# A change to a kernel

A Trainium2 kernel in raw Bass. Each change is traced through the code before it is run; then its result is given, and at the end why.

## The inputs

From the reference program:

~~~python
D_MODEL = 1024
BATCH = 1
SEQ = 256
DEPTH = 2
N_META = 16
BLOCK = 128
PAD = BLOCK - N_META
ROPE_THETA = 10000.0
NORM_EPS = 1e-6
MASK_VALUE = -1e30
MLA_HEADS = 8
MLA_Q_LORA = 256
MLA_KV_LORA = 128
MLA_NOPE = 64
MLA_ROPE = 32
MLA_V = 64
MLA_QK = MLA_NOPE + MLA_ROPE
SB_HEADS = 8
SB_HEAD_DIM = 64
DIFF_HEADS = 4
DIFF_HEAD_DIM = 64
DIFF_V_DIM = 2 * DIFF_HEAD_DIM
N_BRANCHES = 3
MLA_OUT = MLA_HEADS * MLA_V
SB_OUT = SB_HEADS * SB_HEAD_DIM
DIFF_QK = DIFF_HEADS * 2 * DIFF_HEAD_DIM
DIFF_OUT = DIFF_HEADS * DIFF_V_DIM
BRANCH_WIDTH = MLA_OUT + SB_OUT + DIFF_OUT
D_FF = 4 * D_MODEL
IN_SIZES = (MLA_Q_LORA, MLA_KV_LORA, MLA_ROPE,
            SB_OUT, SB_OUT, SB_OUT,
            DIFF_QK, DIFF_QK, DIFF_OUT,
            N_BRANCHES * D_MODEL)
IN_COLS = sum(IN_SIZES)
MOBA_HEAD_DIM = 128
MOBA_HEADS = D_MODEL // (2 * MOBA_HEAD_DIM)
MOBA_BLOCK = 256
MOBA_TOPK = 3
MOBA_QBLOCK = 32
GLA_DV = 128
GLA_HEADS = D_MODEL // (2 * GLA_DV)
GLA_DK = GLA_DV // 2
def setup_inputs(seed=0):
    out = dict(first_inputs(seed))
    for name, value in second_inputs(seed + 1).items():
        if name != "x":
            out[name + "_2"] = value
    return out
def setup_inputs(seed=0):
    import zlib
    import numpy as np
    out = dict(_drawn_inputs(seed))
    spreads = {}
    factors = {'mla_cq_norm_g': 8.0,
     'mla_ckv_norm_g': 6.136,
     'mla_q_norm_g': 8.0,
     'mla_k_norm_g': 7.693,
     'diff_q_norm_g': 3.447,
     'diff_k_norm_g': 3.57,
     'diff_out_norm_g': 3.11,
     'gate_b': 6.011,
     'rpe_bias_2': 10.772,
     'ev_gk_b_2': 8.0,
     'ev_norm_2': 27.923,
     'od_a_log_2': 3.989,
     'od_norm_2': 34.313}
    for name, (base, spread) in spreads.items():
        noise = np.random.default_rng([zlib.crc32(name.encode()), seed]).standard_normal(out[name].shape)
        drawn = base * np.exp(spread * noise) if base else spread * noise
        out[name] = __import__('jax').numpy.asarray(drawn.astype(out[name].dtype))
    for name, factor in factors.items():
        out[name] = (out[name] * factor).astype(out[name].dtype)
    return out
~~~

## The kernel

This version passes the check below. Parts that the changes do not touch are left out, as marked.

~~~python
import math
from contextlib import contextmanager
import numpy as np
import concourse.bass as bass
from concourse import mybir
F32 = mybir.dt.float32
ALU = mybir.AluOpType
ACT = mybir.ActivationFunctionType
AX = mybir.AxisListType.X
P = 128
D = 1024
DC = D // P
SEQ = 256
META = 16
T = META + SEQ
DEPTH = 2
# ... lines 17 to 19 left out
TILES = [(0, META), (META, P), (META + P, P)]
# ... lines 21 to 26 left out
NE, TOPK, NG = 64, 6, 8
ROUTED_SCALE = 2.5
ALPHA = float((2 * DEPTH) ** 0.25)
CH = 64
WSLOT = 2048
BIG = 1e30
# ... lines 33 to 38 stand in the diff
    large = exact + (np.log(d / exact) / math.log(2048 / exact) * 16).astype(np.int32)
    return np.where(dist < exact, dist, np.minimum(large, 31))
# ... lines 41 to 47 left out
def shape_constants():
# ... lines 49 to 82 left out
    oh = np.zeros((P, 512))
    j = np.arange(SEQ)
# ... lines 85 to 91 stand in the diff
    at, out = 0, {}
    for n, w in parts:
        out[n] = (at, w)
        at += w
    return out, at
# ... lines 97 to 103 stand in the diff
         ("ln_ffn_b_2", 16), ("ev_gk_b_2", 2), ("ev_norm_2", 1), ("od_conv_w_2", 96), ("od_norm_2", 1), ("c_2", 8)]
COL_AT, COL_N = columns_of(COL_W)
# ... lines 106 to 112 left out
    for L in range(DEPTH):
# ... lines 114 to 134 left out
class Done:
    def __init__(self, nc, name, known):
        self.sem, self.n, self.known = nc.alloc_semaphore(name), 0, known.get(name, {})
        self.at, self.turns, self.loop = {}, {}, None
    def up(self, instruction, *what):
        instruction.then_inc(self.sem, 1)
        self.n += 1
        if what:
            self.at[what] = self.n
        return self.n
    def mark(self, *what):
        self.at[what] = self.n
    def of(self, *what):
        return self.known.get(what, 1)
# ... lines 149 to 151 left out
        what, i = self.loop
        return self.n + self.turns_of(*what) * i
    def turns_of(self, *what):
        return self.known.get(("turns",) + what, 1)
class Ring:
# ... lines 157 to 160 left out
    def landed(self, n):
        return self.ready[n % self.depth], 16 * (n // self.depth + 1)
def advance(steps, n):
    for _ in range(n):
        next(steps, None)
def run(steps):
    for _ in steps:
        pass
# ... lines 169 to 171 left out
def build(nc, io, out_ap, known):
    te, ve, ac, po, sp = nc.tensor, nc.vector, nc.scalar, nc.gpsimd, nc.sync
    sb = nc.alloc_sbuf_tensor
    PS = nc.alloc_psum_tensor("PS", [P, 8, 512], F32)
    CST, COLS, ROWS = sb("CST", [P, CONST_N], F32), sb("COLS", [P, COL_N], F32), sb("ROWS", [P, ROW_N], F32)
    RTR, GKW, RPE = sb("RTR", [P, DEPTH, DC, NE], F32), sb("GKW", [16, 256], F32), sb("RPE", [32, 4], F32)
    NTI = sb("NTI", [P, DEPTH], mybir.dt.int32)
    EIDI = sb("EIDI", [P, DEPTH, 4 + NOV], mybir.dt.int32)
    LAM = sb("LAM", [P, 8], F32)
    X, H = sb("X", [P, DC, T], F32), sb("H", [P, DC, T], F32)
    MODS = sb("MODS", [P, 6 + DEPTH * 48], F32)
    MOD = MODS[:, 6:].rearrange("p (l c) -> p l c", l=DEPTH)
# ... lines 184 to 196 stand in the diff
    stored = nc.alloc_semaphore("stored")
    EPOCHS = DEPTH + 1
    PES = [Done(nc, f"pe_done{e}", known) for e in range(EPOCHS)]
    VES = [Done(nc, f"ve_done{e}", known) for e in range(EPOCHS)]
    ACS = [Done(nc, f"ac_done{e}", known) for e in range(EPOCHS)]
    POS = Done(nc, "po_done", known)
# ... lines 203 to 215 left out
    def cst(name, parts=P):
        a, w = CONST_AT[name]
        return CST[0:parts, a:a + w]
# ... lines 219 to 227 left out
    S = SEQ
# ... lines 229 to 248 left out
    def gates(c, n=1):
# ... lines 250 to 269 left out
    E_LG, E_BC, E_KE, E_QE, E_KN = [area(14080 + 512 * j, 2, S) for j in range(5)]
# ... lines 271 to 287 left out
    class At:
        def __init__(self):
            self.at = 0
        def get(self, *dims):
            self.at += int(np.prod(dims))
            return area(self.at - int(np.prod(dims)), *dims)
    ar = At()
# ... lines 295 to 306 stand in the diff
    B_GU, B_X, B_D = 4, 5, (6, 7)
    def weights(L, e):
        return [io["experts"][L, e, which] for which in range(3)]
    def weights_at(L, e):
        return [io["experts"][L, bass.ds(e, 1), which].rearrange("o p w -> (o p) w") for which in range(3)]
    @contextmanager
    def repeat(engine, done, n, *what):
        before = done.n
        with engine.Fori(0, n) as i:
            done.loop = what, i
            yield i
            done.loop = None
        done.turns[what] = done.n - before
        if isinstance(n, int):
            done.n = before + n * done.turns[what]
    def tensor_program():
        PE, VE, AC = PES[0], VES[0], ACS[0]
        owed, turn, held = [[] for _ in range(8)], [0], []
# ... lines 325 to 327 left out
        def mm(out, lhsT, rhs, start=True, stop=True):
            return te.matmul(out, lhsT, rhs, start=start, stop=stop, skip_group_check=True)
        def transposed(out, src):
            n = src.shape[0]
            return te.matmul(out, src, ident[0:n, 0:n], start=True, stop=True, is_transpose=True, skip_group_check=True)
        def bank(what, *readers):
# ... lines 334 to 337 left out
            for done, label in owed[b]:
                te.wait_ge(done.sem, done.of(*label))
# ... lines 340 to 348 left out
        def used(n=None):
            dense_at[uses[0] - 1 if n is None else n] = (PES.index(PE), PE.n)
        def sum_k(out, lhs, rhs, more=True):
# ... lines 352 to 357 left out
        def feature_steps(what, src, kc, width, n_slots, readers):
            for s in range(n_slots):
                n, slot = uses[0], take(kc, 256)
                for j in range(2):
                    label = what + (2 * s + j,)
# ... lines 363 to 368 left out
        def token_steps(what, src, kc, tiles, n_slots, readers, step=256):
            for s in range(n_slots):
                use, slot = uses[0], take(kc, step)
                for t, (t0, n) in enumerate(tiles):
                    label = what + (s, t)
# ... lines 374 to 691 left out
        def odd_mixer():
# ... lines 693 to 708 left out
            def by_head(what, t, lhs, rhs, readers):
                for q in range(2):
                    label = (what, t, q)
# ... lines 712 to 790 left out
        def moe_layer(L):
            ring = experts[L]
            n = [0]
            def expert(k, w):
                n[0] += 1
                te.wait_ge(*ring.landed(n[0] - 1))
# ... lines 797 to 817 left out
            for bk in (4, 5):
                for done, label in owed[bk]:
                    te.wait_ge(done.sem, done.of(*label))
# ... lines 821 to 824 left out
                PE.up(m, "shared gate up", L, bk)
            for b in range(8):
# ... lines 827 to 832 stand in the diff
                for t in range(2):
                    m = sum_k(PS[:, 2 * t + q, :], [M_EX[:, 1, k, t * P:(t + 1) * P] for k in range(2)],
                              [slot[:, k, 512 * q:512 * q + 512] for k in range(2)])
# ... lines 836 to 844 stand in the diff
                    w = [slots(2 * g + e, DC, 256) for e in range(2)]
# ... lines 846 to 850 left out
            def down(slots, what):
                w = [slots(e, 2, D) for e in range(2)]
                for q in range(2):
                    for f in range(2):
                        for e in range(2):
# ... lines 856 to 872 stand in the diff
                    te.wait_ge(*ring.landed(first + j))
                    return ring.slot(first + j, k, w)
                return of
            def landed_in(first, i):
                def of(j, k, w):
                    sem, count = ring.landed(first + j)
# ... lines 879 to 920 stand in the diff
        def moe_end(L):
# ... lines 922 to 928 stand in the diff
                    for e in range(2):
                        m = mm(PS[e * CAP:(e + 1) * CAP, B_D[q], :], M_HB[:, f, e * CAP:(e + 1) * CAP],
                               w[e][:, f, 512 * q:512 * q + 512], start=f == 0, stop=f == 1)
                PE.up(m, "last down", L, q)
            for q in range(2):
                te.wait_ge(VE.sem, VE.of("last ye", L, q))
                for t in range(2):
                    m = mm(PS[:, 2 * t + q, :], M_PWT[:, t, :], M_YE[:, q, :], start=False, stop=False)
                PE.up(m, "summed", L, q)
            for b in range(8):
                owed[b] = []
            te.wait_ge(VE.sem, VE.of("y", L, 0))
            te.wait_ge(AC.sem, AC.of("y", L, 1))
            te.wait_ge(VE.sem, VE.of("y", L, 2))
            te.wait_ge(AC.sem, AC.of("y", L, 3))
            for c in range(DC):
                o = bank(("yt", L, c), VE)
                for t in range(2):
                    m = transposed(o[:, t * P:(t + 1) * P], M_Y[:, t, c * P:(c + 1) * P])
                PE.up(m, "yt", L, c)
            layer_norm(("ffn ln", L))
        te.wait_ge(first_loads, 64)
        te.wait_ge(VE.sem, VE.of("acc zeroed"))
        for L in range(DEPTH):
            first_layer(L)
        te.wait_ge(VE.sem, VE.of("ff2 ends", DEPTH - 1))
        ada_sum(PS[:, 0, 0:6], ("last ada sums",))
        te.wait_ge(VE.sem, VE.of("modulations"))
        te.wait_ge(later_loads, 64)
        even_mixer()
        moe_layer(0)
        PE, VE, AC = PES[1], VES[1], ACS[1]
        moe_end(0)
        odd_mixer()
        moe_layer(1)
        PE, VE, AC = PES[2], VES[2], ACS[2]
        moe_end(1)
    def vector_program():
        PE, VE, AC = PES[0], VES[0], ACS[0]
        def own():
            ve.wait_ge(VE.sem, VE.so_far())
# ... lines 970 to 987 left out
        def norm_rope(what, TMt, gain, d, nope, cos, sin, work, L):
# ... lines 989 to 999 left out
            x1, x2 = TMt[:, :, :, nope:nope + hf], TMt[:, :, :, nope + hf:d]
# ... lines 1001 to 1032 left out
        def ada_chunks(s, turn):
            sem, count = ada_landed[s], turn
# ... lines 1035 to 1169 left out
                ve.wait_ge(AC.sem, AC.of("gates", L, br))
# ... lines 1171 to 1482 left out
        def moe_layer(L):
# ... lines 1484 to 1527 left out
            own()
            VE.up(ve.tensor_tensor(M_WT, M_WT, sm.broadcast_to([P, 2, NE]), ALU.mult))
# ... lines 1530 to 1536 stand in the diff
            own()
# ... lines 1538 to 1543 stand in the diff
                VE.up(ve.tensor_scalar(M_FROM, M_CNT, float(q * CAP), None, ALU.is_gt))
                own()
                VE.up(ve.tensor_tensor(M_XE, M_XE, M_FROM, ALU.add))
# ... lines 1547 to 1549 left out
            VE.up(ve.tensor_scalar(M_EVEN, cst("entry")[:, 0:NOV:2], M_FROM[:, NE - 1:NE], None, ALU.is_lt))
# ... lines 1551 to 1553 left out
            VE.up(ve.tensor_scalar(M_NT[:, 1:2], M_NT[:, 0:1], 1.0, None, ALU.add))
            own()
# ... lines 1556 to 1565 stand in the diff
            ve.wait_ge(AC.sem, AC.of("shared sigmoid", L))
            VE.up(ve.tensor_tensor(ex, ex, gp, ALU.mult))
# ... lines 1568 to 1610 stand in the diff
                VE.up(ve.tensor_tensor(M_HM, M_HM, PS[:, B_GU, 256:512], ALU.mult), *what, "hidden")
                if before:
# ... lines 1613 to 1633 stand in the diff
            ve.wait_ge(PE.sem, PE.of("summed", L, 1))
            for t in range(2):
                VE.up(ve.tensor_copy(M_Y[:, t, 0:512], PS[:, 2 * t, :]), "y", L, 2 * t)
            for c in range(DC):
                VE.up(ve.tensor_scalar(X2[:, c, :], X2[:, c, :], ALPHA, None, ALU.mult))
            own()
            for c in range(DC):
                ve.wait_ge(PE.sem, PE.of("yt", L, c))
                VE.up(ve.scalar_tensor_tensor(X2[:, c, :], ps("yt", L, c)[:, 0:S], MOD[:, L, 40 + c:41 + c], X2[:, c, :], ALU.mult, ALU.add),
                      "yt", L, c)
            own()
            layer_norm(("ffn ln", L), lambda c: col("ln_ffn_g_2", 8 * L + c), lambda c: col("ln_ffn_b_2", 8 * L + c))
# ... lines 1646 to 1655 left out
        for L in range(DEPTH):
            first_layer(L)
        ve.wait_ge(PE.sem, PE.of("last ada sums"))
        VE.up(ada_out(PS[:, 0, 0:6], slice(96, 102)))
        own()
        for L in range(DEPTH):
# ... lines 1662 to 1666 left out
        own()
# ... lines 1668 to 1680 stand in the diff
        Copy, Exp, Ln, Square, Abs, Sigmoid = ACT.Copy, ACT.Exp, ACT.Ln, ACT.Square, ACT.Abs, ACT.Sigmoid
        def own():
            if AC.n:
                ac.wait_ge(AC.sem, AC.so_far())
        def act(dst, src, f, bias=0.0, scale=1.0):
            return ac.activation(dst, src, f, bias=bias, scale=scale)
# ... lines 1687 to 1689 left out
        def inverse_root(what, sums, width, n):
            ac.wait_ge(PE.sem, PE.of(*sums))
# ... lines 1692 to 1709 left out
        def norm_rope(what, TMt, d, work, L, between=iter(())):
# ... lines 1711 to 1804 left out
                    ac.wait_ge(VE.sem, VE.of("sb", L, h))
# ... lines 1806 to 1810 left out
                    ac.wait_ge(VE.sem, VE.of("sb", L, h, "logits"))
# ... lines 1812 to 1846 left out
            ac.wait_ge(PE.sem, PE.of(what, "sums"))
            AC.up(act(ST[:, 0:S], ps(what, "sums")[:, 0:S], Copy, scale=1.0 / D), what, "mean")
# ... lines 1849 to 1868 left out
        def even_mixer():
# ... lines 1870 to 1892 left out
            def gla():
# ... lines 1894 to 1902 left out
                last = E_BC.rearrange("p a (n c) -> p a n c", c=CH)[:, :, :, CH - 1]
# ... lines 1904 to 1982 left out
        def moe_layer(L):
            ac.wait_ge(PE.sem, PE.of("router", L))
            AC.up(act(M_SC, ps("router", L)[:, 0:2 * NE].rearrange("p (t e) -> p t e", t=2), Sigmoid), "router", L)
            for t in range(2):
# ... lines 1987 to 2012 stand in the diff
            turns = ac.value_load(NTI[0:1, L:L + 1], min_val=1, max_val=1 + NOV // 2)
            with repeat(ac, AC, turns, "more", L) as i:
                pair(("more", L), lambda done, label: done.of(*label) + done.turns_of("more", L) * i)
            ac.wait_ge(PE.sem, PE.of("before more", L) + PE.turns_of("more", L) * turns)
            ac.wait_ge(VE.sem, VE.of("before more", L) + VE.turns_of("more", L) * turns)
        def moe_end(L):
            ac.wait_ge(PE.sem, PE.of("summed", L, 1))
            for t in range(2):
                AC.up(act(M_Y[:, t, 512:1024], PS[:, 2 * t + 1, :], Copy), "y", L, 2 * t + 1)
            ac.preload_act_table_set("natural_log_exp_and_others")
            layer_norm(("ffn ln", L))
        cut = CONST_AT["mb_add"][0]
        ac.dma_start(X[:], io["xT"]).then_inc(first_loads, 16)
        ac.dma_start(COLS[:], io["cols"]).then_inc(first_loads, 16)
# ... lines 2027 to 2037 left out
        for L in range(DEPTH):
# ... lines 2039 to 2042 left out
        PE, VE, AC = PES[1], VES[1], ACS[1]
# ... lines 2044 to 2046 left out
        PE, VE, AC = PES[2], VES[2], ACS[2]
# ... lines 2048 to 2051 left out
    def gpsimd_program():
        PE, VE, AC = PES[0], VES[0], ACS[0]
        for L in range(DEPTH):
            if L:
                po.wait_ge(VE.sem, VE.of("ff2 ends", L - 1))
            POS.up(po.memset(QTM, 0.0))
            POS.up(po.memset(KTM, 0.0), "mla zeroed", L)
            po.wait_ge(PE.sem, PE.of("mla", L, MLA_H - 1, "out"))
            po.wait_ge(VE.sem, VE.of("attended a", L))
            POS.up(po.memset(DQ, 0.0))
            POS.up(po.memset(DK, 0.0), "diff zeroed", L)
        po.wait_ge(VE.sem, VE.of("even rb", 2))
        po.wait_ge(AC.sem, AC.of("even rb", 3))
        po.dma_start(skew, E_RB).then_inc(skew_stored, 16)
        po.wait_ge(skew_stored, 16)
        for h in range(4):
# ... lines 2068 to 2073 stand in the diff
            for n in range(loads[0], loads[0] + count):
                if n >= dense.depth:
                    epoch, use = dense_at.get(n - dense.depth, (0, 1))
                    sp.wait_ge(PES[epoch].sem, use)
                rows, columns = DENSE[n][3], DENSE[n][5]
                size = rows // P * columns
                sp.dma_start(WD[:, n % dense.depth, 0:size], io["dense"][n, :, 0:size]).then_inc(dense.ready[n % dense.depth], 16)
            loads[0] += count
        def ada_load(L, i, first):
            for s in range(ADA):
                sp.dma_start(WM[:, s], io["ada"][L, 3 * (first + i) + s]).then_inc(ada_landed[s], 16)
        def first_layer(L):
            VE = VES[0]
            load(38)
            for i in range(4):
                load(4)
                if i == 0:
                    sp.wait_ge(VE.sem, VE.of("h2", L))
                else:
                    sp.wait_ge(VE.sem, VE.of("ff1 ada", L) + VE.turns_of("ff1", L) * (i - 1))
                ada_load(L, i, 0)
            for i in range(4):
                load(4)
                if i == 0:
                    sp.wait_ge(VE.sem, VE.of("ff1 ends", L))
                else:
                    sp.wait_ge(VE.sem, VE.of("ff2 ada", L) + VE.turns_of("ff2", L) * (i - 1))
# ... lines 2101 to 2105 left out
        def moe_layer(L):
            PE, VE = PES[L], VES[L]
            ring = experts[L]
            def fill(n, src):
                sem, _ = ring.landed(n)
                sp.dma_start(WM[:, n % ring.depth], src).then_inc(sem, 16)
            def used(label, count=0):
                sp.wait_ge(PE.sem, PE.of(*label) + count)
# ... lines 2114 to 2120 left out
            fill(6, e[1][1])
            used(("shared gate up", L, 5))
# ... lines 2123 to 2132 stand in the diff
                after(("gu", 0))
                fill(n, of(0, 0))
                fill(n + 1, of(0, 1))
                after(("gu", 1))
                fill(n + 2, of(1, 0))
                fill(n + 3, of(1, 1))
# ... lines 2139 to 2150 stand in the diff
                return sp.value_load(EIDI[0:1, L, bass.ds(at, 1)], min_val=0, max_val=NE - 1)
# ... lines 2152 to 2162 stand in the diff
        even_mixer()
        sp.wait_ge(VES[0].sem, VES[0].of("modulations"))
        moe_layer(0)
        odd_mixer()
        sp.wait_ge(PES[1].sem, PES[1].of("kv", 1, 1))
        sp.wait_ge(VES[1].sem, VES[1].of("kv", 1, 1, 1))
        moe_layer(1)
        sp.wait_ge(stored, 16)
# ... lines 2171 to 2175 left out
    counts = {done.sem.name: {**done.at, **{("turns",) + what: n for what, n in done.turns.items()}}
# ... lines 2177 to 2181 left out
def kernel(**inputs):
    import concourse.bacc as bacc
    from concourse.bass_utils import run_bass_kernel_spmd
    get = {k: np.asarray(v) for k, v in inputs.items()}
# ... lines 2186 to 2190 left out
    tokens = np.concatenate([get["meta_tokens"], get["x"][0]], 0)
# ... lines 2192 to 2205 left out
    _, known = program({})
    nc, _ = program(known)
# ... lines 2208 to 2210 left out
~~~

## The check

Each version is built for the chip and then run in the instruction-level simulator with its race detector on. The run must end, and the outputs must be finite and agree with the reference within bounds. A version can fail by a data race, a semaphore race, a deadlock, NaN or inf, wrong values, a read of memory that it has not written, or a refusal by the build. The simulator fills memory that was never written with NaN and refuses most reads of bytes that still belong to an earlier tile.

## Change 1, to the kernel above

~~~diff
--- before.py
+++ after.py
@@ -33,6 +33,8 @@
 CAP = 64
 NOV = SEQ * TOPK // (CAP + 1) + 1
 NENT = NE + NOV
+STATIC = 6
+OUTSIDE = 512
 def rpe_bucket(dist):
     exact = 16
     d = np.maximum(dist, 1).astype(np.float32)
@@ -85,7 +87,8 @@
     oh[rpe_bucket(SEQ - 1 - j), j] = 1
     c["bucket_rev"] = oh
     c["before"] = i[:, None] < i[None]
-    c["iota64"] = np.broadcast_to(np.arange(CAP)[None], (P, CAP))
+    c["iota"] = np.broadcast_to(np.arange(SEQ)[None], (P, SEQ))
+    c["token"] = np.arange(P)[:, None] + np.array([[0, P]]) - OUTSIDE
     c["entry"] = np.broadcast_to(np.arange(NOV)[None], (P, NOV))
     return {n: np.asarray(v, np.float32) for n, v in c.items()}
 def columns_of(parts):
@@ -97,7 +100,7 @@
 CONST_W = [("ident", P), ("ones", P), ("causal_add", SW), ("strict_neg", SW), ("strict_add", SW), ("scan_keep", SW),
            ("mla_cos", 48), ("mla_sin", 48), ("df_cos", 96), ("df_sin", 96), ("mb_add", 384), ("cum", P),
            ("chunk_ones", P), ("strictT", P), ("levelT", 6 * P), ("gla_causalT", CH), ("gla_keep", SEQ),
-           ("bucket_rev", 512), ("before", P), ("iota64", CAP), ("entry", NOV)]
+           ("bucket_rev", 512), ("before", P), ("iota", SEQ), ("token", 2), ("entry", NOV)]
 CONST_AT, CONST_N = columns_of(CONST_W)
 COL_W = [("ln1_g", 16), ("mla_cq_norm_g", 4), ("mla_ckv_norm_g", 2), ("diff_out_norm_g", 2), ("gate_b", 48),
          ("ln2_g", 16), ("ada_b_2", 96), ("ln_mix_g_2", 16), ("ln_mix_b_2", 16), ("ln_ffn_g_2", 16),
@@ -184,13 +187,13 @@
     CA = sb("CA", [P, DC], F32)
     ST = sb("ST", [P, 512], F32)
     EPSC = sb("EPSC", [P, 4], F32)
-    ARENA_N = 19800
+    ARENA_N = 19608
     AR = sb("AR", [P, ARENA_N], F32)
     WD, WM = sb("wdense", [P, 4, WSLOT], F32), sb("wmoe", [P, 6, WSLOT], F32)
     first_loads, later_loads = nc.alloc_semaphore("first_loads"), nc.alloc_semaphore("later_loads")
     dense = Ring(WD, 4, [nc.alloc_semaphore(f"dense_landed{s}") for s in range(4)])
     experts = [Ring(WM, 6, [nc.alloc_semaphore(f"expert_landed{s}_{L}") for s in range(6)]) for L in range(DEPTH)]
-    tails = [[nc.alloc_semaphore(f"tail_landed{s}_{L}") for s in range(2)] for L in range(DEPTH)]
+    tails = [[nc.alloc_semaphore(f"tail_landed{s}_{L}") for s in (1, 2)] for L in range(DEPTH)]
     ADA = 3
     ada_landed = [nc.alloc_semaphore(f"ada_landed{s}") for s in range(ADA)]
     skew_stored, skew_loaded = nc.alloc_semaphore("skew_stored"), nc.alloc_semaphore("skew_loaded")
@@ -295,12 +298,17 @@
     M_SC, M_SE, M_WT = ar.get(2, NE), ar.get(2, 72), ar.get(2, NE)
     M_G8, M_GS, M_GM = ar.get(2, 8, 8), ar.get(2, 12), ar.get(2, 8)
     M_M8, M_RP, M_Y = ar.get(2, 8), ar.get(2, 72), ar.get(2, D)
-    M_RK, M_WA = ar.get(2, NENT + 4), ar.get(2, NENT + 4)
+    M_RK, M_WA = ar.get(2, NENT + 4), ar.get(2, NENT // 2 + 2, 3)
     M_SEL, M_CNT, M_XE = ar.get(2, NE), ar.get(NE), ar.get(NE)
     M_FROM, M_ONES = ar.get(NE), ar.get(NE)
     M_NT, M_EVEN = ar.get(2), ar.get(NOV // 2)
-    M_HT, M_EX, M_XG = ar.get(2, D), ar.get(2, 2, S), ar.get(DC, P)
-    M_PM, M_PW, M_PWT = ar.get(2, 2, CAP), ar.get(2, 2, CAP), ar.get(2, P)
+    M_HT, M_EX, M_XG, M_XT = ar.get(2, D), ar.get(2, 2, S), ar.get(DC, P), ar.get(D)
+    M_PM, M_PWT, M_IW = ar.get(2, 2, CAP), ar.get(2, P), ar.get(NENT // 2 + 2, 3)
+    M_IX = sb("IX", [P, 2], mybir.dt.uint32)
+    M_NUM = ar.get(SEQ)
+    tokens = [nc.dram_tensor(f"tokens{L}", (SEQ, D), F32, kind="Internal").ap() for L in range(DEPTH)]
+    tokens_stored = [nc.alloc_semaphore(f"tokens_stored{L}") for L in range(DEPTH)]
+    tokens_landed = [nc.alloc_semaphore(f"tokens_landed{L}") for L in range(DEPTH)]
     M_HB, M_YE, M_HM = ar.get(2, P), ar.get(2, 512), ar.get(256)
     M_MEM, M_ENT = ar.get(NOV, NE), ar.get(NOV)
     M_T1, M_FP, M_RP1, M_EID = ar.get(NOV, NE), ar.get(NE), ar.get(2, NE), ar.get(4 + NOV)
@@ -827,6 +835,12 @@
                 for done, label in owed[b]:
                     te.wait_ge(done.sem, done.of(*label))
                 owed[b] = []
+            def numbers(p, *label):
+                for t in range(2):
+                    m = mm(PS[:, B_D[1], 0:3], M_PM[:, t], M_WA[:, t, bass.ds(p, 1), :], start=t == 0, stop=t == 1)
+                PE.up(m, *label)
+            te.wait_ge(VE.sem, VE.of("chosen 0", L))
+            numbers(0, "numbers 0", L)
             te.wait_ge(VE.sem, VE.of("shared hidden", L))
             slot = expert(2, D)
             for q in range(2):
@@ -836,9 +850,7 @@
             PE.up(m, "shared down", L)
             def gather(half, what):
                 for c in range(4):
-                    o = PS[:, B_X, c * P:(c + 1) * P]
-                    mm(o, M_HT[:, 0, (4 * half + c) * P:(4 * half + c + 1) * P], M_PM[:, 0], start=True, stop=False)
-                    m = mm(o, M_HT[:, 1, (4 * half + c) * P:(4 * half + c + 1) * P], M_PM[:, 1], start=False, stop=True)
+                    m = transposed(PS[:, B_X, c * P:(c + 1) * P], M_XT[:, (4 * half + c) * P:(4 * half + c + 1) * P])
                 PE.up(m, *what)
             def gate_up(slots, what):
                 for g in range(2):
@@ -856,17 +868,13 @@
                             m = mm(PS[e * CAP:(e + 1) * CAP, B_D[q], :], M_HB[:, f, e * CAP:(e + 1) * CAP],
                                    w[e][:, f, 512 * q:512 * q + 512], start=f == 0, stop=f == 1)
                     PE.up(m, *what, q)
-            def add_up(q):
+            def add_up(q, what):
                 for t in range(2):
                     m = mm(PS[:, 2 * t + q, :], M_PWT[:, t, :], M_YE[:, q, :], start=False, stop=False)
-                return m
+                PE.up(m, *what, q)
             def turn_hidden(what):
                 for f in range(2):
                     m = transposed(PS[:, B_D[0], f * P:(f + 1) * P], M_HM[:, f * P:(f + 1) * P])
-                PE.up(m, *what)
-            def turn_weights(what):
-                for t in range(2):
-                    m = transposed(PS[:, B_D[1], t * P:(t + 1) * P], M_PW[:, t].rearrange("p e s -> p (e s)"))
                 PE.up(m, *what)
             def landed(first):
                 def of(j, k, w):
@@ -879,42 +887,47 @@
                     te.wait_ge(sem, count + 16 * i)
                     return ring.slot(first + j, k, w)
                 return of
-            def pair(what, slots, before, at):
-                PE.mark(*what, "gathered before")
+            def pair(what, p, slots, landings, before, at):
+                PE.at[what + ("added before",)] = PE.n - 1
                 te.wait_ge(AC.sem, at(AC, what + ("x1 read before",)))
                 gate_up(lambda j, k, w: slots(j, k, w), what + ("gu",))
                 if before:
                     te.wait_ge(AC.sem, at(AC, what + ("turned before",)))
+                    te.wait_ge(VE.sem, at(VE, what + ("numbers before",)))
                     down(lambda j, k, w: slots(4 + j, k, w), what + ("d",))
-                te.wait_ge(VE.sem, at(VE, what + ("chosen",)))
+                te.wait_ge(tokens_landed[L], landings)
                 gather(0, what + ("x0",))
                 if before:
                     te.wait_ge(VE.sem, at(VE, what + ("ye", 0)))
-                    add_up(0)
+                    add_up(0, what + ("added",))
                 te.wait_ge(AC.sem, at(AC, what + ("x0",)))
                 gather(1, what + ("x1",))
+                te.wait_ge(VE.sem, at(VE, what + ("chosen",)))
                 if before:
                     te.wait_ge(VE.sem, at(VE, what + ("ye", 1)))
-                    add_up(1)
+                numbers(p + 2, *what, "numbers")
+                if before:
+                    add_up(1, what + ("added",))
                 te.wait_ge(VE.sem, at(VE, what + ("hidden",)))
                 turn_hidden(what + ("hb",))
-                te.wait_ge(VE.sem, at(VE, what + ("pw",)))
-                turn_weights(what + ("pwt",))
-            te.wait_ge(VE.sem, VE.of("first chosen", L))
-            te.wait_ge(VE.sem, VE.of("shared hidden", L))
+            te.wait_ge(VE.sem, VE.of("chosen 1", L))
+            numbers(1, "numbers 1", L)
+            te.wait_ge(tokens_landed[L], 16)
             gather(0, ("first x0", L))
             te.wait_ge(AC.sem, AC.of("first x0", L))
             gather(1, ("first x1", L))
             static = lambda done, label: done.of(*label)
-            pair(("pair0", L), landed(3), False, static)
-            pair(("pair1", L), landed(7), True, static)
-            with repeat(te, PE, NE // 2 - 3, "pairs", L) as i:
-                pair(("pairs", L), landed_in(13, i), True,
+            pair(("pair", L, 0), 0, landed(3), 32, False, static)
+            for p in range(1, STATIC):
+                pair(("pair", L, p), p, landed(7 + 6 * (p - 1)), 16 * (p + 2), True, static)
+            n0 = 7 + 6 * (STATIC - 1)
+            with repeat(te, PE, NE // 2 - 1 - STATIC, "pairs", L) as i:
+                pair(("pairs", L), i + STATIC, landed_in(n0, i), 16 * (STATIC + 2) + 16 * i, True,
                      lambda done, label: done.of(*label) + done.turns_of("pairs", L) * i)
             PE.mark("before more", L)
             turns = te.value_load(NTI[0:1, L:L + 1], min_val=1, max_val=1 + NOV // 2)
             with repeat(te, PE, turns, "more", L) as i:
-                pair(("more", L), landed_in(13 + 6 * (NE // 2 - 3), i), True,
+                pair(("more", L), i + (NE // 2 - 1), landed_in(n0 + 6 * (NE // 2 - 1 - STATIC), i), 16 * (NE // 2 + 1) + 16 * i, True,
                      lambda done, label: done.of(*label) + done.turns_of("more", L) * i)
             te.wait_ge(VE.sem, VE.of("before more", L) + VE.turns_of("more", L) * turns)
             te.wait_ge(AC.sem, AC.of("before more", L) + AC.turns_of("more", L) * turns)
@@ -922,7 +935,8 @@
             ring = tails[L]
             def slots(j, k, w):
                 te.wait_ge(ring[j], 16)
-                return WM[:, j, 0:k * w].rearrange("p (k w) -> p k w", k=k)
+                return WM[:, 1 + j, 0:k * w].rearrange("p (k w) -> p k w", k=k)
+            te.wait_ge(VE.sem, VE.of("last weights", L))
             w = [slots(e, 2, D) for e in range(2)]
             for q in range(2):
                 for f in range(2):
@@ -1530,7 +1544,9 @@
             VE.up(ve.memset(M_RK, -1.0))
             VE.up(ve.memset(M_WA, 0.0))
             own()
-            VE.up(ve.tensor_copy(M_WA[:, :, 0:NE], M_WT))
+            for t in range(2):
+                VE.up(ve.tensor_copy(M_WA[:, t, 0:NE // 2, 1:3], M_WT[:, t].rearrange("p (a b) -> p a b", b=2)))
+                VE.up(ve.tensor_copy(M_WA[:, t, :, 0], cst("token")[:, t:t + 1].broadcast_to([P, NENT // 2 + 2])))
             ve.wait_ge(PE.sem, PE.of("ranks", L))
             rk = M_RK[:, :, 0:NE]
             VE.up(ve.scalar_tensor_tensor(rk, ps("ranks", L)[:, 0:2 * NE].rearrange("p (t e) -> p t e", t=2), 1.0, M_SEL, ALU.add, ALU.mult))
@@ -1538,6 +1554,7 @@
             VE.up(ve.tensor_scalar(rk, rk, -1.0, None, ALU.add))
             VE.up(ve.tensor_copy(M_CNT, ps("ranks", L)[:, 2 * NE:3 * NE]), "ranks", L)
             VE.up(ve.memset(M_ONES, 1.0))
+            VE.up(ve.tensor_scalar(M_NUM, cst("iota"), -float(OUTSIDE), None, ALU.add))
             own()
             VE.up(ve.tensor_scalar(M_XE, M_CNT, float(CAP), None, ALU.is_gt))
             for q in (2, 3):
@@ -1556,10 +1573,14 @@
             VE.up(ve.tensor_copy(NTI[:, L:L + 1], M_NT[:, 1:2]), "turns", L)
             for t in range(2):
                 copy(("ht", L, t, 0), M_HT[:, t, 0:512], ps("ht", L, t, 0))
-            def choose(cols, *label):
-                VE.up(ve.tensor_tensor(M_PM, cst("iota64").unsqueeze(1).unsqueeze(1).broadcast_to([P, 2, 2, CAP]),
-                                       M_RK[:, :, cols].unsqueeze(3).broadcast_to([P, 2, 2, CAP]), ALU.is_equal), *label)
-            choose(slice(0, 2), "first chosen", L)
+            def choose(p, *label):
+                VE.up(ve.tensor_tensor(M_PM, cst("iota")[:, 0:CAP].unsqueeze(1).unsqueeze(1).broadcast_to([P, 2, 2, CAP]),
+                                       M_RK[:, :, bass.ds(p * 2, 2)].unsqueeze(3).broadcast_to([P, 2, 2, CAP]), ALU.is_equal), *label)
+            def numbers(p, column, *label):
+                o = PS[:, B_D[1], 0:3]
+                VE.up(ve.tensor_copy(M_IW[:, bass.ds(p, 1), :], o))
+                VE.up(ve.tensor_scalar(M_IX[:, column:column + 1], o[:, 0:1], float(OUTSIDE), float(SEQ - 1), ALU.add, ALU.min), *label)
+            choose(0, "chosen 0", L)
             ex, hb = M_EX[:, 0], M_EX[:, 1]
             gp = PS[:, 4, :].rearrange("p (f s) -> p f s", f=2)
             up = PS[:, 5, :].rearrange("p (f s) -> p f s", f=2)
@@ -1568,43 +1589,59 @@
             own()
             ve.wait_ge(PE.sem, PE.of("shared gate up", L, 5))
             VE.up(ve.tensor_tensor(hb, ex, up, ALU.mult), "shared hidden", L)
+            ve.wait_ge(PE.sem, PE.of("numbers 0", L))
+            numbers(0, 0, "numbers 0", L)
+            choose(1, "chosen 1", L)
+            ve.wait_ge(PE.sem, PE.of("numbers 1", L))
+            numbers(1, 1, "numbers 1", L)
             ent = cst("entry")
             grid = [P, NOV, NE]
             jb = ent.unsqueeze(2).broadcast_to(grid)
-            VE.up(ve.tensor_tensor(M_FP, M_FROM, M_XE, ALU.subtract))
-            VE.up(ve.tensor_scalar(M_RP1, rk, 1.0, None, ALU.add))
-            VE.up(ve.tensor_tensor(M_MEM, jb, M_FROM.unsqueeze(1).broadcast_to(grid), ALU.is_lt))
-            own()
-            VE.up(ve.tensor_tensor(M_T1, jb, M_FP.unsqueeze(1).broadcast_to(grid), ALU.is_lt))
-            own()
-            VE.up(ve.tensor_tensor(M_MEM, M_MEM, M_T1, ALU.subtract))
-            own()
-            def of_entry(out, values):
-                VE.up(ve.tensor_tensor(M_T1, M_MEM, values.unsqueeze(1).broadcast_to(grid), ALU.mult))
-                own()
-                VE.up(ve.tensor_reduce(out, M_T1, AX, ALU.add))
-                own()
-            of_entry(M_ENT, M_FP)
-            VE.up(ve.tensor_tensor(M_ENT, M_ENT, ent, ALU.subtract))
-            own()
-            VE.up(ve.tensor_scalar(M_ENT, M_ENT, -1.0, float(CAP), ALU.add, ALU.mult))
-            for t in range(2):
-                more = M_RK[:, t, NE:NENT]
-                of_entry(more, M_RP1[:, t])
-                VE.up(ve.tensor_tensor(more, more, M_ENT, ALU.add))
-                own()
-                VE.up(ve.tensor_scalar(more, more, -1.0, None, ALU.add))
-                of_entry(M_WA[:, t, NE:NENT], M_WA[:, t, 0:NE])
-            of_entry(M_EID[:, 4:4 + NOV], cst("iota64")[:, 0:NE])
-            for j in range(4):
-                VE.up(ve.memset(M_EID[:, j:j + 1], float(NE - 4 + j)))
-            own()
-            VE.up(ve.tensor_copy(EIDI[:, L, :], M_EID), "entries", L)
-            def pair(what, cols, next_cols, before, at):
-                ve.wait_ge(PE.sem, at(PE, what + ("gathered before",)))
-                VE.up(ve.tensor_tensor(M_PW, M_PM, M_WA[:, :, cols].unsqueeze(3).broadcast_to([P, 2, 2, CAP]), ALU.mult), *what, "pw")
-                own()
-                choose(next_cols, *what, "chosen")
+            def entries():
+                VE.up(ve.tensor_tensor(M_FP, M_FROM, M_XE, ALU.subtract))
+                VE.up(ve.tensor_scalar(M_RP1, rk, 1.0, None, ALU.add))
+                VE.up(ve.tensor_tensor(M_MEM, jb, M_FROM.unsqueeze(1).broadcast_to(grid), ALU.is_lt))
+                own()
+                VE.up(ve.tensor_tensor(M_T1, jb, M_FP.unsqueeze(1).broadcast_to(grid), ALU.is_lt))
+                own()
+                VE.up(ve.tensor_tensor(M_MEM, M_MEM, M_T1, ALU.subtract))
+                own()
+                yield
+                def of_entry(out, values):
+                    VE.up(ve.tensor_tensor(M_T1, M_MEM, values.unsqueeze(1).broadcast_to(grid), ALU.mult))
+                    own()
+                    sums = M_T1 if len(out.shape) == 2 else M_T1.rearrange("p (a b) e -> p a b e", b=2)
+                    VE.up(ve.tensor_reduce(out, sums, AX, ALU.add))
+                    own()
+                of_entry(M_ENT, M_FP)
+                VE.up(ve.tensor_tensor(M_ENT, M_ENT, ent, ALU.subtract))
+                own()
+                VE.up(ve.tensor_scalar(M_ENT, M_ENT, -1.0, float(CAP), ALU.add, ALU.mult))
+                yield
+                for t in range(2):
+                    more = M_RK[:, t, NE:NENT]
+                    of_entry(more, M_RP1[:, t])
+                    VE.up(ve.tensor_tensor(more, more, M_ENT, ALU.add))
+                    own()
+                    VE.up(ve.tensor_scalar(more, more, -1.0, None, ALU.add))
+                    of_entry(M_WA[:, t, NE // 2:NENT // 2, 1:3], M_WT[:, t])
+                    yield
+                of_entry(M_EID[:, 4:4 + NOV], cst("iota")[:, 0:NE])
+                for j in range(4):
+                    VE.up(ve.memset(M_EID[:, j:j + 1], float(NE - 4 + j)))
+                own()
+                VE.up(ve.tensor_copy(EIDI[:, L, :], M_EID), "entries", L)
+            def weights_turned(p):
+                for q in range(2):
+                    half = slice(CAP * q, CAP * q + CAP)
+                    VE.up(ve.tensor_scalar(M_PWT[half].rearrange("p t s -> p (t s)"), M_NUM[half], M_IW[half, bass.ds(p, 1), 0],
+                                           M_IW[half, bass.ds(p, 1), 1 + q], ALU.is_equal, ALU.mult))
+            def pair(what, p, before, at):
+                VE.at[what + ("numbers before",)] = VE.n
+                if before:
+                    ve.wait_ge(PE.sem, at(PE, what + ("added before",)))
+                    weights_turned(p - 1)
+                choose(p + 2, *what, "chosen")
                 ve.wait_ge(AC.sem, at(AC, what + ("sigmoid",)))
                 VE.up(ve.tensor_tensor(M_HM, M_HM, PS[:, B_GU, 0:256], ALU.mult))
                 own()
@@ -1613,21 +1650,29 @@
                     for q in range(2):
                         ve.wait_ge(PE.sem, at(PE, what + ("d", q)))
                         VE.up(ve.tensor_copy(M_YE[:, q, :], PS[:, B_D[q], :]), *what, "ye", q)
+                ve.wait_ge(PE.sem, at(PE, what + ("numbers",)))
+                numbers(p + 2, 0, *what, "numbers")
             static = lambda done, label: done.of(*label)
             own()
-            pair(("pair0", L), slice(0, 2), slice(2, 4), False, static)
-            pair(("pair1", L), slice(2, 4), slice(4, 6), True, static)
-            with repeat(ve, VE, NE // 2 - 3, "pairs", L) as i:
-                pair(("pairs", L), bass.ds(i * 2 + 4, 2), bass.ds(i * 2 + 6, 2), True,
-                     lambda done, label: done.of(*label) + done.turns_of("pairs", L) * i)
+            more_entries = entries()
+            for p in range(STATIC):
+                pair(("pair", L, p), p, p > 0, static)
+                own()
+                advance(more_entries, 1)
+            run(more_entries)
+            own()
+            with repeat(ve, VE, NE // 2 - 1 - STATIC, "pairs", L) as i:
+                pair(("pairs", L), i + STATIC, True, lambda done, label: done.of(*label) + done.turns_of("pairs", L) * i)
             VE.mark("before more", L)
             turns = ve.value_load(NTI[0:1, L:L + 1], min_val=1, max_val=1 + NOV // 2)
             with repeat(ve, VE, turns, "more", L) as i:
-                pair(("more", L), bass.ds(i * 2 + (NE - 2), 2), bass.ds(i * 2 + NE, 2), True,
-                     lambda done, label: done.of(*label) + done.turns_of("more", L) * i)
+                pair(("more", L), i + (NE // 2 - 1), True, lambda done, label: done.of(*label) + done.turns_of("more", L) * i)
             ve.wait_ge(PE.sem, PE.of("before more", L) + PE.turns_of("more", L) * turns)
             ve.wait_ge(AC.sem, AC.of("before more", L) + AC.turns_of("more", L) * turns)
-        def moe_end(L):
+            return lambda: weights_turned(turns + (NE // 2 - 2))
+        def moe_end(L, last_weights):
+            last_weights()
+            VE.mark("last weights", L)
             for q in range(2):
                 ve.wait_ge(PE.sem, PE.of("last down", L, q))
                 VE.up(ve.tensor_copy(M_YE[:, q, :], PS[:, B_D[q], :]), "last ye", L, q)
@@ -1668,13 +1713,13 @@
         VE.up(ve.tensor_copy(X2, x_moved), "modulations")
         own()
         even_mixer()
-        moe_layer(0)
+        last_weights = moe_layer(0)
         PE, VE, AC = PES[1], VES[1], ACS[1]
-        moe_end(0)
+        moe_end(0, last_weights)
         odd_mixer()
-        moe_layer(1)
+        last_weights = moe_layer(1)
         PE, VE, AC = PES[2], VES[2], ACS[2]
-        moe_end(1)
+        moe_end(1, last_weights)
         VE.mark("finished")
     def scalar_program():
         PE, VE, AC = PES[0], VES[0], ACS[0]
@@ -1987,26 +2032,24 @@
                 copy(("ht", L, t, 1), M_HT[:, t, 512:1024], ps("ht", L, t, 1))
             ac.wait_ge(PE.sem, PE.of("shared gate up", L, 4))
             AC.up(act(M_EX[:, 0], PS[:, 4, :].rearrange("p (f s) -> p f s", f=2), Sigmoid), "shared sigmoid", L)
-            def tokens(half, label, count):
+            def x_half(half, label, count):
                 ac.wait_ge(PE.sem, count)
                 AC.up(act(M_XG[:, 4 * half:4 * half + 4, :], PS[:, B_X, :].rearrange("p (c s) -> p c s", c=4), Copy), *label)
-            tokens(0, ("first x0", L), PE.of("first x0", L))
-            tokens(1, ("first x1", L), PE.of("first x1", L))
+            x_half(0, ("first x0", L), PE.of("first x0", L))
+            x_half(1, ("first x1", L), PE.of("first x1", L))
             def pair(what, at):
-                AC.at[what + ("x1 read before",)] = AC.n - (0 if what[0] == "pair0" else 2)
+                AC.at[what + ("x1 read before",)] = AC.n - (0 if what == ("pair", L, 0) else 1)
                 AC.at[what + ("turned before",)] = AC.n
                 ac.wait_ge(PE.sem, at(PE, what + ("gu", 1)))
                 AC.up(act(M_HM, PS[:, B_GU, 0:256], Sigmoid), *what, "sigmoid")
-                tokens(0, what + ("x0",), at(PE, what + ("x0",)))
-                tokens(1, what + ("x1",), at(PE, what + ("x1",)))
+                x_half(0, what + ("x0",), at(PE, what + ("x0",)))
+                x_half(1, what + ("x1",), at(PE, what + ("x1",)))
                 ac.wait_ge(PE.sem, at(PE, what + ("hb",)))
                 AC.up(act(M_HB, PS[:, B_D[0], 0:2 * P].rearrange("p (f s) -> p f s", f=2), Copy), *what, "hb")
-                ac.wait_ge(PE.sem, at(PE, what + ("pwt",)))
-                AC.up(act(M_PWT, PS[:, B_D[1], 0:2 * P].rearrange("p (t s) -> p t s", t=2), Copy), *what, "pwt")
             static = lambda done, label: done.of(*label)
-            pair(("pair0", L), static)
-            pair(("pair1", L), static)
-            with repeat(ac, AC, NE // 2 - 3, "pairs", L) as i:
+            for p in range(STATIC):
+                pair(("pair", L, p), static)
+            with repeat(ac, AC, NE // 2 - 1 - STATIC, "pairs", L) as i:
                 pair(("pairs", L), lambda done, label: done.of(*label) + done.turns_of("pairs", L) * i)
             AC.mark("before more", L)
             ac.wait_ge(VE.sem, VE.of("turns", L))
@@ -2068,6 +2111,37 @@
             for o, n, c0 in ((255, P, 0), (127, 2 * P, P)):
                 src = bass.AP(tensor=skew.tensor, offset=512 * h + o, ap=[[4 * 512 - 1, P], [1, n]])
                 po.dma_start(E_BIAS[:, h, c0:c0 + n], src).then_inc(skew_loaded, 16)
+        def moe_layer(L):
+            PE, VE, AC = PES[L], VES[L], ACS[L]
+            for t in range(2):
+                po.wait_ge(VE.sem, VE.of("ht", L, t, 0))
+                po.wait_ge(AC.sem, AC.of("ht", L, t, 1))
+                po.dma_start(tokens[L][t * P:(t + 1) * P], M_HT[:, t, :]).then_inc(tokens_stored[L], 16)
+            POS.up(po.memset(M_XT, 0.0), "tokens zeroed", L)
+            po.wait_ge(POS.sem, POS.of("tokens zeroed", L))
+            po.wait_ge(tokens_stored[L], 32)
+            def fetch(column):
+                po.indirect_dma_start(M_XT, None, tokens[L],
+                                      bass.IndirectOffsetOnAxis(M_IX[:, column:column + 1], 0)).then_inc(tokens_landed[L], 16)
+            po.wait_ge(VE.sem, VE.of("numbers 0", L))
+            fetch(0)
+            po.wait_ge(VE.sem, VE.of("numbers 1", L))
+            po.wait_ge(PE.sem, PE.of("first x1", L))
+            fetch(1)
+            for p in range(STATIC):
+                po.wait_ge(VE.sem, VE.of("pair", L, p, "numbers"))
+                fetch(0)
+            with po.Fori(0, NE // 2 - 1 - STATIC) as i:
+                po.wait_ge(VE.sem, VE.of("pairs", L, "numbers") + VE.turns_of("pairs", L) * i)
+                fetch(0)
+            po.wait_ge(VE.sem, VE.of("turns", L))
+            turns = po.value_load(NTI[0:1, L:L + 1], min_val=1, max_val=1 + NOV // 2)
+            with po.Fori(0, turns) as i:
+                po.wait_ge(VE.sem, VE.of("more", L, "numbers") + VE.turns_of("more", L) * i)
+                fetch(0)
+            po.wait_ge(tokens_landed[L], 16 * (NE // 2 + 1) + 16 * turns)
+        for L in range(DEPTH):
+            moe_layer(L)
     def sync_program():
         loads = [0]
         def load(count):
@@ -2123,10 +2197,10 @@
             fill(7, e[2][0])
             used(("shared down", L))
             fill(8, e[3][0])
-            used(("pair0", L, "gu", 0))
+            used(("pair", L, 0, "gu", 0))
             fill(9, e[2][1])
             fill(10, e[3][1])
-            used(("pair0", L, "gu", 1))
+            used(("pair", L, 0, "gu", 1))
             fill(11, e[0][2])
             fill(12, e[1][2])
             def turn(n, of, after):
@@ -2139,12 +2213,17 @@
                 after(("d", 1))
                 fill(n + 4, of(2, 0))
                 fill(n + 5, of(2, 1))
+            for p in range(2, STATIC):
+                gates = [weights(L, 2 * p + q) for q in range(2)]
+                downs = [weights(L, 2 * p - 2 + q) for q in range(2)]
+                turn(1 + 6 * p, lambda which, q: (downs if which == 2 else gates)[q][which], lambda label: used(("pair", L, p - 1) + label))
             per = PE.turns_of("pairs", L)
-            with sp.Fori(0, NE // 2 - 3) as i:
-                gates = [weights_at(L, i * 2 + (4 + q)) for q in range(2)]
-                downs = [weights_at(L, i * 2 + (2 + q)) for q in range(2)]
-                turn(13, lambda which, q: (downs if which == 2 else gates)[q][which],
-                     lambda label: sp.wait_ge(PE.sem, PE.of("pair1", L, *label) + per * i))
+            n0 = 1 + 6 * STATIC
+            with sp.Fori(0, NE // 2 - 1 - STATIC) as i:
+                gates = [weights_at(L, i * 2 + (2 * STATIC + q)) for q in range(2)]
+                downs = [weights_at(L, i * 2 + (2 * STATIC - 2 + q)) for q in range(2)]
+                turn(n0, lambda which, q: (downs if which == 2 else gates)[q][which],
+                     lambda label: sp.wait_ge(PE.sem, PE.of("pair", L, STATIC - 1, *label) + per * i))
             sp.wait_ge(VE.sem, VE.of("entries", L))
             turns = sp.value_load(NTI[0:1, L:L + 1], min_val=1, max_val=1 + NOV // 2)
             def entry(at):
@@ -2152,11 +2231,11 @@
             with sp.Fori(0, turns) as i:
                 gates = [weights_at(L, entry(i * 2 + (2 + q))) for q in range(2)]
                 downs = [weights_at(L, entry(i * 2 + q)) for q in range(2)]
-                turn(13, lambda which, q: (downs if which == 2 else gates)[q][which],
+                turn(n0, lambda which, q: (downs if which == 2 else gates)[q][which],
                      lambda label: sp.wait_ge(PE.sem, PE.of("more", L, *label) - per + per * i))
-            sp.wait_ge(PE.sem, PE.of("before more", L) + per * turns)
+            sp.wait_ge(PE.sem, PE.of("more", L, "gu", 0) - per + per * turns)
             for q in range(2):
-                sp.dma_start(WM[:, q],
+                sp.dma_start(WM[:, 1 + q],
                              weights_at(L, entry(turns * 2 + q))[2]).then_inc(tails[L][q], 16)
         for L in range(DEPTH):
             first_layer(L)
~~~

### Trace

1. Hunks, in order.
- STATIC=6, OUTSIDE=512. Constants: "iota" [P,256] and "token" [P,2] replace "iota64". CST +194 floats, arena −192.
- `tails` semaphores renamed; tails move to WM slots 1 and 2.
- M_WA becomes [2,46,3]. M_XT, M_IW, M_NUM, M_IX (uint32) are new, M_PW goes. DRAM `tokens` and two semaphores per layer are new.
- TensorE: `numbers` into bank 7 columns 0:3; `gather` transposes M_XT; `turn_weights` goes; labels and landings change.
- VectorE: M_WA fill, `numbers`, `entries()` as a generator, `weights_turned`, `last_weights`.
- ScalarE: M_PWT copy goes. GpSimd: token store, memset, indirect fetches. SP: static turns, later loop, earlier tail.

2. Space. NOV = 1536//65+1 = 24, NENT = 88. The M_ areas run: M_SC..M_WT 400, to M_Y 2776, M_RK 184 and M_WA 276 to 3236, to M_EVEN 3634, M_HT..M_XT to 8754, M_PM/M_PWT/M_IW to 9404, M_NUM 9660, M_HM 11196, M_EID 14512. That is under 19608. SBUF grows 776 − 768 + 8 = 16 bytes before padding; the total cannot be formed. The largest printed mixer area ends at 14080+5·512 = 16640; the other areas are left out.

3. Do the numbers mean what is intended? `c["token"]` holds token−512, so a filled slot sums to −512..−257 and an empty one to 0. `ALU.add` 512 then `min` 255 gives 0..255 for filled slots and 255 for empty ones: always a legal row. `M_NUM` is −512..−257, so an empty slot's 0 matches nothing and its weight row is zero. Weight column 1+q serves partitions 64q..64q+63, and M_WA columns 1:3 hold experts 2p and 2p+1. M_PWT is [slot, token], the lhsT that `add_up` needs. Right values.

4. Index ends. The pairs loop has 32−1−6 = 25 trips, p = 6..30; "more" has p = 31..43 at 13 turns. `numbers(p + 2)` reaches 45 of 46; `choose(p + 2)` reaches columns 90,91 of 92. `last_weights` uses turns+30, the last pair. Unfilled tails have RK −1 and, in columns 1:3, WA 0 from the memsets.

5. Fetch counts. F0 and F1 precede the pairs; pair p issues F(p+2). Pair 0 waits 32; pair 1 waits 48; p=6 waits 16·8; p=31 waits 16·33; GpSimd ends on 16·33+16·turns against 2+6+25+turns fetches. Can two fetches be in flight on this semaphore? F1 waits "first x1", which follows TensorE's wait for 16. F(p+2) waits VE "numbers" of pair p, which waits on TensorE numbers, which follows the wait for F(p+1). One at a time, so each full 16 means landed data.

6. M_XT and M_IX reuse. F(p+2) overwrites M_XT after TensorE "numbers" of pair p, issued after `gather(1,...)`; matmuls complete in order, so both gathers have read. VectorE rewrites M_IX column 0 only after that same TensorE count, hence after F(p+1) landed. For F0, column 0 is next written in pair 0, after 32. M_XT's memset is closed by the wait on "tokens zeroed", and the DRAM rows by `po.wait_ge(tokens_stored[L], 32)`. The memset itself follows both engines' "ht" copies, which come after the mixer's arena use.

7. Bank 7. Who can still be reading it when `numbers` writes? In pair p≥1, TensorE has waited `("ye", 1)`, VectorE's last read of the down result. The earlier numbers read is closed by `("numbers before",)` ahead of `down`. Pair 0 has no down; its "chosen" count comes after VectorE's numbers 1, and VectorE is FIFO. "numbers 1" waits "chosen 1", after VectorE's numbers 0. "numbers 0" follows the owed loop over all eight banks.

8. M_PM. `choose(p+2)` rewrites it in pair p. The last reader, TensorE numbers(p+1), was awaited at the end of pair p−1 or as "numbers 1". TensorE waits "chosen" before reading. Closed.

9. M_PWT. Pair p≥1 waits `("added before",)`, set to PE.n−1. A before-pair increments gu0, gu1, d0, d1, x0, added0, x1, numbers, added1, hb: ten, so n−1 is added1. In pair 1 it lands on pair 0's numbers, with no reader to protect. TensorE reads M_PWT after "ye" 0, later on VectorE than `weights_turned`. M_IW[p−1] was written three pairs earlier, with a TensorE round trip (or own()) between.

10. ScalarE offsets. The pair now ends x0, x1, hb, so AC.n−1 is x1; pair 0 uses AC.n, which is "first x1". The removed "shared hidden" wait before the first gather remains earlier, before shared down, and closes bank 5. The removed "pw" wait goes with M_PW, and the removed "pwt" wait with ScalarE's M_PWT copy.

11. `entries()` has yields after MEM, after ENT, and after each t: four, so the fifth advance ends it; six are made. Each advance follows own(), and own() closes the last. It writes M_RK columns 64..87 and M_WA pairs 32..43 while static pairs read at most 7. Pair p=30 is the first to read 32, and TensorE waits on its "chosen". `of_entry` output [P,12,2] matches [P,12,2,64].

12. WM ring. Pair p uses first = 7+6(p−1) = 1+6p; SP fills 1+6p for p=2..5, then n0 = 37 on both sides. 37 mod 6 = 1: gates in 1,2, ups in 3,4, downs in 5,0. The tail waits the last turn's gu 0, `of("more","gu",0) - per + per*turns`, with per equal (ten) for both loops; slots 1,2 are then consumed and SP refills nothing after. TensorE reads `WM[:, 1 + j]` after tails reach 16. The static label pair 5 plus per·i is likewise right.

13. Deadlock? TensorE in pair p needs F(p+1), which needs numbers from pair p−1, already past. VectorE's order is weights, chosen, hidden, ye, numbers; TensorE asks for ye 0, chosen, ye 1, and for hidden after its numbers, but VectorE's chosen and hidden are earlier. `entries` waits on no other engine. No cycle appears.

14. Epoch change. `last_weights()` runs after VE rebinds to VES[1]; the closure sees that VE, and "last weights" marks its second increment. VectorE had waited for TensorE's last "more" before, so M_PWT is free; TensorE waits the mark.

15. Operand legality. `tensor_scalar` takes two fp32 pointer scalars on the same partitions as its input; one PSUM input per VectorE op; M_IX is 4-byte in SBUF. Two doubts remain: a pointer scalar at a register offset, `M_IW[half, bass.ds(p, 1), 0]`, and `tensor_copy` of [P,3] into [P,1,3]. The Trainium skill does not say anything against either, and element counts agree.

16. Weighing: no ordering or value fault was found. The riskiest new access is the indirect fetch rewriting M_XT, closed by `po.wait_ge(VE.sem, VE.of("pairs", L, "numbers") + ...)` behind TensorE's numbers. The remaining risk is a builder refusal over step 15 or the unprinted space total. The forecast is a pass.

Verdict before the run: it passes the check (chance of passing: 77 in 100).

### Result

The version failed with a data race.

~~~text
RaceCondition: Single-core race (core 0)
WRITE(AR) without proper synchronization with prior op WRITE(AR) that updates tokens_landed0 to 560, but this WRITE only waited on tokens_landed0 >= 544. The prior op is SDMA packets on SWDGE queue 0 (qPoolDynamic) engines 0,1,2,3,4,5,6,7,8,9,10,11,12,13,14,15 (#45 on engine 0).
Prior Instruction I-12068 :  PL DMACopy out=[dt.float32@AR_set+7730:[[19608, 128], [1, 1024]]] in=[dt.float32@tokens0_set:[[1024, 256], [1, 1024]], dt.uint32@IX_set:[[2, 128], [1, 1]], R[Pool_last_index_12066]] queue=qPoolDynamic mode=Copy oob_is_err=True cce_op=AluOpType.bypass single_packet=False ant_dge_precooked=False  update:S[tokens_landed0]+=16
Current Instruction I-9456 : DVE TensorScalarPtr wait:S[ac_done1]>=7 out=[dt.float32@AR_set+8192:[[19608, 128], [1, 256]]] in=[dt.float32@AR_set+11416:[[19608, 128], [1, 256]], dt.float32@COLS_set+251:[[356, 128], [1, 1]]] op0=AluOpType.mult reverse0=False op1=AluOpType.bypass reverse1=False apply_transpose=False is_tensor_scalar_addr=False is_scalar_tensor_tensor=False is_tensor_tensor_scan=False negate_second_output=False  update:S[ve_done1]++1
~~~

## Trying a fix

The prior write is the indirect fetch into M_XT, AR+7730 with 1024 elements; the current one is a VectorE multiply into AR+8192 by COLS+251, the first "od_conv_w_2" column, so likely the odd mixer. Fetches number 2 + 6 + 25 + turns; 560 = 16·35 gives turns = 2. The last "more" pair waits for 16·33 + 16·(turns − 1) = 544 and then calls for one further fetch, which no gather reads. Only GpSimd waits for 560. The added `fetch(0)` loop over "more" sets this off: the next phase reuses the arena while that DMA may still write. VectorE must wait for the full count before `moe_end`. One wait there suffices: "last weights" and "last ye" lead to TensorE's "summed", and ScalarE follows that. `moe_layer` serves both layers.

~~~diff
--- before.py
+++ after.py
@@ -1670,4 +1670,5 @@
             ve.wait_ge(PE.sem, PE.of("before more", L) + PE.turns_of("more", L) * turns)
             ve.wait_ge(AC.sem, AC.of("before more", L) + AC.turns_of("more", L) * turns)
+            ve.wait_ge(tokens_landed[L], 16 * (NE // 2 + 1) + 16 * turns)
             return lambda: weights_turned(turns + (NE // 2 - 2))
         def moe_end(L, last_weights):
~~~

With two turns VectorE now waits for 560 before any write of `moe_end` or the odd mixer. The same wait closes the last fetch's read of M_IX before layer 1 rewrites it. GpSimd needs only the last "more" numbers, issued earlier, so no cycle arises, and no further increment follows. No space changes. The odd mixer, layer 1 and the final values have not been proved by the stopped run; a second fault there is the main risk. Chance of passing: 84 in 100.

The patched version passed the check.

The run confirms that one VectorE wait for the full count closes the reported race, with right values and no deadlock; it was not run on a chip. The racing write itself stands in lines left out, so its place in the odd mixer is read from the operands in the message. This cures the fault and keeps all of the change. The last fetch can no longer overlap `last_weights()` and the "last ye" copies. TensorE could take the wait instead, before "summed"; dropping the spare fetch would be another way.

## Why change 1 failed

The deciding rule is the Trainium skill's DMA page: only the full completion count shows that data landed. Before the change the gather was a matmul on M_HT, so no token fetch wrote the arena there. A late fetch could overwrite the mixer's data on a chip too; the work of `moe_end` in between makes that less likely (inferred, not run).

The trace in hindsight. Step 5 counted the fetches and wrote "GpSimd ends on 16·33+16·turns", but did not ask which other engine waits that far. It proved that two fetches do not overlap, which holds, and that says nothing of the last one's landing before later users.

Step 6 checked M_XT against its past readers and against the earlier mixer, not against the arena's next user. Step 2 had placed M_XT below 8754, and its M_ areas up to 14512 overlap the mixer area that it saw, which starts at 14080; reuse of the arena by a mixer was in view. Its claim for M_IX stops short in the same way: layer 1's `numbers(0, 0, "numbers 0", L)` rewrites column 0, and no printed VectorE wait before the patch covers the last fetch of layer 0, which reads that column.

Step 16 closed the "riskiest" access with the wait before the fetch; that line orders its start, not its landing. Step 13's no-deadlock claim holds, and the doubts of step 15 came to nothing: the patched version was built and passed. No second fault appeared.

To carry over. When a change adds a prefetching DMA into a shared arena, subtract the last count any consumer waits for from the total issued, and find which engine orders the leftover transfer before the arena's next writer; a wait on the issuing queue alone orders no other engine.
